# A change to a kernel

A Trainium2 kernel in raw Bass. Each change is traced through the code before it is run; then its result is given, and at the end why.

## The inputs

From the reference program:

~~~python
D_MODEL = 1024
BATCH = 1
SEQ = 512
DEPTH = 2
NORM_EPS = 1e-6
ROPE_BASE = 10000.0
RW_HEADS = 4
RW_HEAD_DIM = 64
RW_DIM = RW_HEADS * RW_HEAD_DIM
RW_DECAY_RANK = 32
RW_A_RANK = 32
RW_V_RANK = 32
RW_GATE_RANK = 64
RW_GN_EPS = 64e-5
RW_IN = 3 * RW_DIM + RW_DECAY_RANK + RW_A_RANK + RW_GATE_RANK
RET_HEADS = 4
RET_HEAD_DIM = 64
RET_DIM = RET_HEADS * RET_HEAD_DIM
RET_CHUNK = 128
RET_IN = 4 * RET_DIM
MLA_HEADS = 8
MLA_NOPE = 64
MLA_ROPE = 32
MLA_V = 64
MLA_Q_RANK = 384
MLA_KV_RANK = 256
MLA_DIM = MLA_HEADS * MLA_V
MLA_IN = MLA_Q_RANK + MLA_KV_RANK + MLA_ROPE
ATTN_BLOCK = 128
IN_DIM = RW_IN + RET_IN + MLA_IN
MIX_DIM = RW_DIM + RET_DIM + MLA_DIM
D_FF = -(-(8 * D_MODEL) // (3 * 256)) * 256
N_EVEN = (DEPTH + 1) // 2
N_ODD = DEPTH // 2
RG_WIDTH = D_MODEL
RG_HEADS = 8
RG_HEAD_DIM = RG_WIDTH // RG_HEADS
RG_CONV = 4
RG_C = 8.0
RG_CONV_LEFT = 2
SC_WIDTH = D_MODEL
SC_CONV = 3
SC_CONV_LEFT = 1
EVEN_IN = 2 * RG_WIDTH + 4 * SC_WIDTH
GLA_HEADS = 4
def setup_inputs(seed=0):
    out = dict(first_inputs(seed))
    for name, value in second_inputs(seed + 1).items():
        if name != "x":
            out[name + "_2"] = value
    return out
def setup_inputs(seed=0):
    import zlib
    import numpy as np
    out = dict(_drawn_inputs(seed))
    spreads = {}
    factors = {'rw_gn_b': 3.125,
     'rw_v0': 28.192,
     'mla_q_norm': 3.71,
     'rg_gate_b_2': 8.0,
     'rw_v1': 6.404,
     'rw_v2': 6.641}
    for name, (base, spread) in spreads.items():
        noise = np.random.default_rng([zlib.crc32(name.encode()), seed]).standard_normal(out[name].shape)
        drawn = base * np.exp(spread * noise) if base else spread * noise
        out[name] = jnp.asarray(drawn.astype(out[name].dtype))
    for name, factor in factors.items():
        out[name] = (out[name] * factor).astype(out[name].dtype)
    return out
~~~

## The kernel

This version passes the check below. Parts that the changes do not touch are left out, as marked.

~~~python
from contextlib import ExitStack
import numpy as np
import concourse.bass as bass
from concourse import mybir
ALU = mybir.AluOpType
ACT = mybir.ActivationFunctionType
F32 = mybir.dt.float32
F32R = mybir.dt.float32r
I32 = mybir.dt.int32
AX_X = mybir.AxisListType.X
P = 128
D = 1024
T = 512
NT = T // P
DT = D // P
DEPTH = 2
EPS = 1e-6
RW_H, RW_HD = 4, 64
RW_DIM = RW_H * RW_HD
RW_HP = RW_DIM // P
RW_PA = 7
RW_GN_EPS = 64e-5
RW_CHUNK = 64
NC = T // RW_CHUNK
HALF_E = float(np.exp(-0.5))
RET_H = 4
MLA_H, MLA_NOPE, MLA_ROPE, MLA_V = 8, 64, 32, 64
MLA_QK = MLA_NOPE + MLA_ROPE
QT, KVT = 3, 2
Q_RANK, KV_RANK = QT * P, KVT * P
MLA_SCALE = MLA_QK ** -0.5
D_FF = 2816
FT = D_FF // P
FH = FT // 2
GLA_H, GLA_DV = 4, 256
GLA_CHUNK = 64
BANKS = 8
SLOTS = 2
SLOT = 2048
NEG = -3.0e38
LEVELS = (2, 4, 8, 16, 32)
GLA_PARTS = ((0, 2), (1, 3), (5,), (4, 6))
PAR = {}
def _par(name, n):
    PAR[name] = (sum(c for _, c in PAR.values()), n)
# ... lines 46 to 55 left out
NPAR = sum(c for _, c in PAR.values())
CON = {}
def _con(name, n):
    CON[name] = (sum(c for _, c in CON.values()), n)
_con("ident", P)
_con("ones", P)
_con("inv_freq", 2)
_con("ones_eps", P)
FIRST_CON = 3 * P + 2
# ... lines 65 to 72 left out
NCON = sum(c for _, c in CON.values())
def constants():
    c = np.zeros((P, NCON), np.float32)
    def put(name, a):
        o, n = CON[name]
        c[:, o:o + n] = a
# ... lines 79 to 81 left out
    put("ident", np.eye(P))
    put("ones", 1.0)
    put("ones_eps", EPS)
    put("ones64", same)
# ... lines 86 to 156 left out
def is_split(name):
    return not name.startswith(("q_up", "kv_up"))
def pack_slabs(x):
    def cols(w, start, n):
        k = w.shape[0] // P
        return np.transpose(w[:, start:start + n].reshape(k, P, n), (1, 0, 2)).reshape(P, k * n)
    def padded(w, start, n, at):
        z = np.zeros((P, w.shape[0] // P, P), np.float32)
        z[:, :, at:at + n] = cols(w, start, n).reshape(P, -1, n)
        return z.reshape(P, -1)
    def tiles(w, *starts):
        return np.concatenate([cols(w, s, P) for s in starts], axis=1)
# ... lines 169 to 213 left out
def pack_gates(x):
    return np.ascontiguousarray(x["rg_gate_w_2"][0].reshape(4, DT, P, P).transpose(2, 1, 0, 3).reshape(P, DT, 4 * P))
def pack_params(x):
    a = np.zeros((P, NPAR), np.float32)
    def put(name, v):
        o, n = PAR[name]
        a[:, o:o + n] = v.reshape(n, P).T
# ... lines 221 to 242 left out
NSMALL = GLR + 2 * T
def pack_small(x):
    a = np.zeros((P, NSMALL), np.float32)
    for l in range(DEPTH):
        o = LORA + l * RW_DIM
        a[0:32, o:o + RW_DIM] = x["rw_w2"][l]
        a[32:64, o:o + RW_DIM] = x["rw_a2"][l]
        a[64:128, o:o + RW_DIM] = x["rw_g2"][l]
    a[:, V1:V1 + 64] = np.transpose(x["rw_v1"][0].reshape(2, P, 32), (1, 0, 2)).reshape(P, 64)
    a[0:32, V2:V2 + RW_DIM] = x["rw_v2"][0]
    for d in range(2):
        a[16 * d:16 * d + 16, GLR + d * T:GLR + (d + 1) * T] = x["gla_w_gate_lr_2"][0, d]
    return a
class Count:
    def __init__(self):
        self.given, self.seen = {}, {}
        self.sem, self.value = None, 0
    def up(self, sem):
        self.given[id(sem)] = self.given.get(id(sem), 0) + 1
        self.sem, self.value = sem, self.given[id(sem)]
        return sem
    def next(self, sem, n=1):
        self.seen[id(sem)] = self.seen.get(id(sem), 0) + n
        return self.seen[id(sem)]
def two_blocks(nc, x_in, pos_in, slabs_in, par_in, small_in, gates_in, con_in, out):
    with ExitStack() as ctx:
        def sb(name, shape, dt=F32):
            return ctx.enter_context(nc.sbuf_tensor(name, shape, dt))
        def sem(name):
            return ctx.enter_context(nc.semaphore(name))
# ... lines 273 to 296 left out
        banks = [ctx.enter_context(nc.psum_tensor(f"bank{i}", [P, T], F32)) for i in range(BANKS)]
        def A(t, n=1):
            return arena[:, t:t + n, :]
        def R(t):
            return arena_split[:, t, :]
        def flat(t, n):
            return arena[:, t:t + n, :].rearrange("p a b -> p (a b)")
        def cst(name):
            o, n = CON[name]
            return con[:, o:o + n]
        def pr(name, m=0):
            o, _ = PAR[name]
            return par[:, o + m:o + m + 1]
# ... lines 310 to 318 left out
        psum_ready, act_released, dve_released = sem("psum_ready"), sem("act_released"), sem("dve_released")
# ... lines 320 to 377 left out
        HN_HIGH, HN_LOW = 31, 39
        MIX_ORDER = (4, 5, 6, 7, 2, 3, 0, 1)
        MIX_HIGH = {4: 33, 5: 34, 6: 35, 7: 36, 2: 31, 3: 32, 0: 25, 1: 26}
        EVEN_ORDER = (8, 9, 10, 11, 12, 13, 14, 0, 1, 2, 3, 4, 5, 6, 15, 7)
        FF_HIGH, FF_LOW = list(range(10, 21)), list(range(21, 31)) + [4]
# ... lines 383 to 386 left out
        def rg_a(d):
            return A((30, 47)[d])[:, 0, :]
        def ring_tile(side, n):
            return side[:, n // 4, n % 4 * T:(n % 4 + 1) * T]
        def gla_t(hd, d, i):
            n = 3 * d + i
            return ring_tile(ring_high_plain, n) if hd % 3 == 2 else A((25, 47)[hd % 3] + n)[:, 0, :]
        def gv(j):
            return flat(8 + 2 * j, 2)
        def gla_state(hd, d, n):
            o = (d * 7 + n - 1) * 256
            if hd % 2:
                return flat(35, 7)[:, o:o + 256]
            return ring_low_plain[:, o // SLOT, o % SLOT:o % SLOT + 256]
        GLA_KT, GLA_PT, GLA_O, GLA_SQ, GLA_DEV = 31, 33, 42, 44, 46
        def gla_mix(m):
            return m // 2 + 4 * (m % 2)
        def finished(key):
            return book[key][0] + 1
        def bank(key):
            return banks[book[key][0] % BANKS]
        def taken(key):
            _, who, count = book[key]
            return released[who], count
        block = ctx.enter_context(nc.Block())
        @block.tensor
        def _(pe):
            cnt = Count()
            def group(key, owner):
                n = len(order)
                if n >= BANKS:
                    _, who, count = book[order[n - BANKS]]
                    pe.wait_ge(released[who], count)
                owned[owner].append(key)
                book[key] = (n, owner, len(owned[owner]))
                order.append(key)
                return banks[n % BANKS]
            def slab(name):
                n = slab_index[name]
                slot = n % SLOTS
                pe.wait_ge(slab_loaded[slot], 16 * (n // SLOTS + 1))
                slab_group[n] = len(order)
                return ring[:, slot, :]
            def split_slab(name):
                slab_group[slab_index[name]] = len(order)
                n = split_index[name]
                pe.wait_ge(slab_split, n + 1)
                return ring_high[:, n % SLOTS, :], ring_low[:, n % SLOTS, :]
            def product(out, weight, right, start, stop):
                pe.matmul(out, weight[0], right[0], start=start, stop=False)
                pe.matmul(out, weight[0], right[1], start=False, stop=False)
                return pe.matmul(out, weight[1], right[0], start=False, stop=stop)
            def split_gemm(key, owner, weights, rights, step=None):
                b = group(key, owner)
                for k, (w, r) in enumerate(zip(weights, rights)):
                    if step:
                        step(k)
                    mm = product(b[:, :], w, r, k == 0, k == len(weights) - 1)
                mm.then_inc(psum_ready, 1)
            def parts(highs, lows):
                return [(R(a), R(b)) for a, b in zip(highs, lows)]
            def split_tiles(pair_of_views, first, kt):
                high, low = pair_of_views
                return [(high[:, first + k * P:first + (k + 1) * P], low[:, first + k * P:first + (k + 1) * P])
                        for k in range(kt)]
            def gemm(key, owner, out_rows, weights, rights, step=None, N=T):
                b = group(key, owner)
                for k, (w, r) in enumerate(zip(weights, rights)):
                    if step:
                        step(k)
                    mm = pe.matmul(b[out_rows, 0:N], w, r, start=(k == 0), stop=(k == len(weights) - 1))
                mm.then_inc(psum_ready, 1)
            hn_parts = parts(range(HN_HIGH, HN_HIGH + DT), range(HN_LOW, HN_LOW + DT))
            rows = slice(0, P)
            def wtiles(view, first, kt, m=P):
                return [view[:, first + k * m:first + (k + 1) * m] for k in range(kt)]
            def pair(name, keys, owners, step=None):
                for n, (key, owner) in enumerate(zip(keys, owners)):
                    split_gemm(key, owner, split_tiles(split_slab(name), n * DT * P, DT), hn_parts,
                               step if n == 0 else None)
            def parts_step(k):
                pe.wait_ge(parts_ready, cnt.next(parts_ready))
            def token_major(out, name, j, start, stop):
                high, low = split_slab(name)
                js = slice(j * P, (j + 1) * P)
                for k in range(DT):
                    ks = slice(k * 256, (k + 1) * 256)
                    mm = product(out, tuple(x[:, js] for x in hn_parts[k]), (high[:, ks], low[:, ks]),
                                 start and k == 0, stop and k == DT - 1)
                return mm
            def norm_sum(tag):
                pe.wait_ge(squares_summed, cnt.next(squares_summed))
                gemm(("ss", tag), "act", rows, [cst("ones")], [A(51)[:, 0, :]])
            def latent_norms(l):
                pe.wait_ge(con_loaded, 16)
                pe.wait_ge(small_loaded, 16)
                pe.wait_ge(latent_squares_ready, cnt.next(latent_squares_ready))
                gemm(("mqs", l), "act", rows, [cst("ones")] * QT, [A(m)[:, 0, :] for m in range(QT)])
                gemm(("mkvs", l), "act", rows, [cst("ones")] * KVT, [A(QT + m)[:, 0, :] for m in range(KVT)])
                gemm(("krot", l), "dve", slice(64, 96), [cst("rot_mla")[64:96, :]], [A(30)[64:96, 0, :]])
            def retention_rope(l):
                for i in range(4):
                    pe.wait_ge(*taken(("rqk", l, i)))
                    gemm(("rrot", l, i), "dve", rows, [cst("rot_ret")], [A(17 + i)[:, 0, :]])
            def low_rank(l, n, r):
                w = small[:, LORA + l * RW_DIM:LORA + (l + 1) * RW_DIM]
                for hp in range(2):
                    gemm(("z", l, n, hp), "act", rows, [w[r, hp * P:(hp + 1) * P]], [A(16)[r, 0, :]])
            def decay_and_rate(l):
                pe.wait_ge(lora_ready, cnt.next(lora_ready))
                low_rank(l, 0, slice(0, 32))
                low_rank(l, 1, slice(32, 64))
            def mla(l):
                q96, k96 = A(0, 8), A(31, 8)
                pe.wait_ge(latent_ready, cnt.next(latent_ready))
                for n in range(2):
                    v = slab(f"q_up{l}_{n}")
                    for i in range(4):
                        hd = 4 * n + i
                        v = slab(f"q_up{l}_{n}")
                        gemm(("q", l, hd), "act", slice(0, MLA_QK), wtiles(v, i * QT * MLA_QK, QT, MLA_QK),
                             [A(25 + k)[:, 0, :] for k in range(QT)])
                lat = [A(28 + k)[:, 0, :] for k in range(KVT)]
                for hd in range(MLA_H):
                    v = slab(f"kv_up{l}")
                    gemm(("kn", l, hd), "act", slice(0, 64), wtiles(v, hd * KVT * 64, KVT, 64), lat)
                    pe.wait_ge(*taken(("q", l, hd)))
                    gemm(("qrot", l, hd), "dve", slice(64, 96), [cst("rot_mla")[64:96, :]], [q96[64:96, hd, :]])
                for j in range(NT):
                    v = slab(f"kv_up{l}")
                    gemm(("vt", l, j), "act", rows, [r[:, j * P:(j + 1) * P] for r in lat],
                         wtiles(v, MLA_H * KVT * 64, KVT, T))
                decay_and_rate(l)
                pe.wait_ge(krope_spread, cnt.next(krope_spread))
                units = [(hd, i) for hd in range(MLA_H) for i in range(NT)]
                for u in range(len(units) + 3):
                    if u < len(units):
                        hd, i = units[u]
                        if i == 0:
                            pe.wait_ge(*taken(("kn", l, hd)))
                            pe.wait_ge(qrope_ready, cnt.next(qrope_ready))
                        gemm(("s", l, u), "act", rows, [q96[0:MLA_QK, hd, i * P:(i + 1) * P]],
                             [k96[0:MLA_QK, hd, 0:(i + 1) * P]], N=(i + 1) * P)
                    if 0 <= u - 2 < len(units):
# ... lines 531 to 533 left out
                        for j in range(units[w][1] + 1):
                            mm = pe.transpose(b[:, j * P:(j + 1) * P], A(47 + w % 3)[:, 0, j * P:(j + 1) * P],
                                              cst("ident"))
                        mm.then_inc(psum_ready, 1)
                    if 0 <= u - 3 < len(units):
# ... lines 539 to 541 left out
                        if w == 0:
                            pe.wait_ge(*taken(("vt", l, NT - 1)))
                        gemm(("pv", l, w), "dve", rows, [A(50 + w % 2)[:, 0, j * P:(j + 1) * P] for j in range(i + 1)],
                             [A(39 + j)[:, 0, hd * 64:(hd + 1) * 64] for j in range(i + 1)], N=64)
                if l:
                    gemm(("vlow", l), "act", slice(0, 32), [small[:, V1 + 32 * k:V1 + 32 * (k + 1)] for k in range(2)],
                         [A(14 + k)[:, 0, :] for k in range(2)])
                pe.wait_ge(kk_square_ready, cnt.next(kk_square_ready))
                for hp in range(2):
                    gemm(("kks", l, hp), "act", rows, [cst("ones64")], [A(hp)[:, 0, :]])
                pe.wait_ge(*taken(("pv", l, len(units) - 1)))
                for m in range(4):
                    b = group(("ot", l, m), "act")
                    for i in range(NT):
                        mm = pe.transpose(b[:, i * P:(i + 1) * P], A(43 + i)[:, 0, m * P:(m + 1) * P], cst("ident"))
                    mm.then_inc(psum_ready, 1)
                if l:
                    pe.wait_ge(*taken(("vlow", l)))
                    for hp in range(2):
                        gemm(("vgate", l, hp), "act", rows, [small[0:32, V2 + hp * P:V2 + (hp + 1) * P]],
                             [A(2)[0:32, 0, :]])
            def retention(l):
                for hp in range(2):
                    if hp == 0:
                        pe.wait_ge(ret_rope_ready, cnt.next(ret_rope_ready))
                    for e in range(2):
                        r = slice(64 * e, 64 * e + 64)
                        for j in range(NT):
                            gemm(("rs", l, 2 * hp + e, j), "dve", rows, [A(19 + hp)[r, 0, j * P:(j + 1) * P]],
                                 [A(17 + hp)[r, 0, j * P:T]], N=T - j * P)
                for hp in range(2):
# ... lines 573 to 585 left out
                for hp in range(2):
                    pe.wait_ge(*taken(("ry", l, hp)))
                    gemm(("rss", l, hp), "act", rows, [cst("ones64")], [A(41 + hp)[:, 0, :]])
            def rwkv(l):
                pe.wait_ge(bonus_product_ready, cnt.next(bonus_product_ready))
                for hp in range(2):
                    gemm(("bonus", l, hp), "dve", rows, [cst("ones64")], [A(37 + hp)[:, 0, :]])
                pe.wait_ge(scan_inputs_ready, cnt.next(scan_inputs_ready))
                pe.wait_ge(values_ready, cnt.next(values_ready))
                for n, src in enumerate((14, 33, 35, 27)):
                    if src == 27:
                        pe.wait_ge(k_carried, cnt.next(k_carried))
                    for hp in range(2):
                        b = group(("tok", l, n, hp), "act")
                        for j in range(NT):
                            mm = pe.transpose(b[:, j * P:(j + 1) * P], A(src + hp)[:, 0, j * P:(j + 1) * P],
                                              cst("ident"))
                        mm.then_inc(psum_ready, 1)
                Af, Bf, Kf, Rf = 33, 29, 12, 10
                def gram(key, owner, left, right, hp, e):
                    b = group(key, owner)
                    r = slice(64 * e, 64 * e + 64)
                    for j in range(NT):
                        mm = pe.matmul(b[:, j * P:(j + 1) * P], A(left + hp)[r, 0, j * P:(j + 1) * P],
                                       A(right + hp)[r, 0, j * P:(j + 1) * P], start=(j == 0), stop=(j == NT - 1))
                    mm.then_inc(psum_ready, 1)
                def tokm(t, j, hd):
                    return flat(t, 2)[:, j * RW_DIM + hd * 64:j * RW_DIM + (hd + 1) * 64]
# ... lines 614 to 678 left out
                def own_scores(n):
                    name, left, hp, e = own[n]
                    gram((name, l, hp, e), "dve", left, Rf, hp, e)
# ... lines 682 to 722 left out
                for hp in range(2):
                    pe.wait_ge(*taken(("y", l, hp)))
                    gemm(("ymean", l, hp), "dve", rows, [cst("ones64")], [A(49 + hp)[:, 0, :]])
                for hp in range(2):
                    pe.wait_ge(y_squares_ready, cnt.next(y_squares_ready))
                    gemm(("yvar", l, hp), "act", rows, [cst("ones64")], [A(51 + hp)[:, 0, :]])
            pe.wait_ge(ones_loaded, 16)
            for l in range(DEPTH):
# ... lines 731 to 754 left out
                def out_weights(m):
                    return split_tiles(split_slab(f"out{l}_{m // 2}"), (m % 2) * DT * P, DT)
# ... lines 757 to 781 left out
            pe.wait_ge(squares_summed, cnt.next(squares_summed))
            gemm(("ss", "even"), "act", rows, [cst("ones"), cst("ones_eps")], [A(46)[:, 0, :], A(51)[:, 0, :]])
            gemm(("ss", "final"), "act", rows, [cst("ones")], [A(51)[:, 0, :]])
            def rg_gates(m):
                if m < 2:
                    pe.wait_ge(first_gates_loaded, 16)
                else:
                    pe.wait_ge(gates_loaded, 16)
                pe.wait_ge(conv_ready, cnt.next(conv_ready))
                for n in range(4):
                    w = A(m)[:, 0, n * P:(n + 1) * P]
                    gemm(("gate_ri", m, n // 2, n % 2), "act", rows, [w], [A(19 + m % 2)[:, 0, :]])
            for m in range(DT):
                pair(f"even_xa_za{m}", [("xa", m), ("za", m)], ["act"] * 2, parts_step if m == 0 else None)
# ... lines 796 to 808 left out
            for m, (bk, w) in enumerate(held):
                for k in EVEN_ORDER[-2:]:
                    if m == 0:
                        parts_step(k)
                    mm = product(bk[:, :], w[k], mix[k], False, k == EVEN_ORDER[-1])
                mm.then_inc(psum_ready, 1)
            for m in range(2, DT):
                w = split_tiles(split_slab(f"even_out{m}"), 0, 2 * DT)
                split_gemm(("eo", m), "act", [w[k] for k in EVEN_ORDER], [mix[k] for k in EVEN_ORDER])
            norm_sum("even_post")
            def square_step(m):
                pe.wait_ge(residual_square_ready, m + 1)
            gemm(("ss", "odd"), "act", rows, [cst("ones")] * DT, [A(m)[:, 0, :] for m in range(DT)], square_step)
            for n in range(4):
                pair(f"odd_qk{n}", [("qk", 2 * n), ("qk", 2 * n + 1)], ["act"] * 2, parts_step if n == 0 else None)
            split_gemm("lr", "act", split_tiles(split_slab("odd_lr"), 0, DT), hn_parts)
            def gla_gates(hd):
                pe.wait_ge(*taken("lr"))
                for d in range(2):
                    gemm(("gz", hd, d), "dve", rows, [small[0:32, GLR + d * T + hd * P:GLR + d * T + (hd + 1) * P]],
                         [A(24)[0:32, 0, :]])
            gla_gates(0)
            gla_gates(1)
            for n in range(4):
                for jj in range(2):
                    b = group(("gv", n, jj), "act")
                    for i in range(2):
                        mm = token_major(b[:, i * 256:(i + 1) * 256], f"odd_v{n}", 2 * jj + i, i == 0, i == 1)
                    slab_group[slab_index[f"odd_v{n}"]] = len(order) - 1
                    mm.then_inc(psum_ready, 1)
            for n in range(4):
                pair(f"odd_r{n}", [("gr", 2 * n), ("gr", 2 * n + 1)], ["act"] * 2)
            def gla_scores(hd):
                pe.wait_ge(gla_inputs_ready, cnt.next(gla_inputs_ready))
                for d in range(2):
                    b = group(("gs", hd, d), "dve")
                    for j in range(NT):
                        js = slice(j * P, (j + 1) * P)
                        mm = pe.matmul(b[:, js], gla_t(hd, d, 2)[:, js], gla_t(hd, d, 1)[:, js], start=(j == 0), stop=(j == NT - 1))
                    mm.then_inc(psum_ready, 1)
                for d in range(2):
                    b = group(("gkt", hd, d), "act")
                    for j in range(NT):
                        js = slice(j * P, (j + 1) * P)
                        mm = pe.transpose(b[:, js], gla_t(hd, d, 0)[:, js], cst("ident"))
                    mm.then_inc(psum_ready, 1)
                for steps in GLA_PARTS:
                    for d in range(2):
                        pe.wait_ge(*taken(("gkt", hd, d)))
                        b = group(("gkv", hd, d, steps), "dve")
                        for i, step in enumerate(steps):
                            c = step if d == 0 else NC - 1 - step
                            j, r = c // 2, slice(64 * (c % 2), 64 * (c % 2) + 64)
                            mm = pe.matmul(b[:, i * 256:(i + 1) * 256], A(GLA_KT + d)[r, 0, j * P:(j + 1) * P],
                                           gv(j)[r, hd * 256:(hd + 1) * 256], start=(i == 0),
                                           stop=(i == len(steps) - 1))
                        mm.then_inc(psum_ready, 1)
            def gla_outputs(hd):
                pe.wait_ge(gla_pt_ready, cnt.next(gla_pt_ready))
                for d in range(2):
                    pe.wait_ge(*taken(("gkv", hd, d, GLA_PARTS[-1])))
                for eh in range(2):
                    b = group(("go", hd, eh), "act")
                    for j in range(NT):
                        js = slice(j * P, (j + 1) * P)
                        pe.matmul(b[:, js], gv(j)[:, hd * 256 + eh * P:hd * 256 + (eh + 1) * P], A(GLA_PT + hd % 2)[:, 0, js],
                                  start=(j == 0), stop=False)
                    for n in range(1, NC):
                        for d in range(2):
                            c = n if d == 0 else NC - 1 - n
                            s = gla_state(hd, d, n)
                            mm = pe.matmul(b[:, c * 64:(c + 1) * 64], s[:, eh * P:(eh + 1) * P],
                                           gla_t(hd, d, 1)[:, c * 64:(c + 1) * 64], start=False,
                                           stop=(n == NC - 1 and d == 1))
                    mm.then_inc(psum_ready, 1)
                for eh in range(2):
                    pe.wait_ge(*taken(("go", hd, eh)))
                gemm(("gss", hd), "act", rows, [cst("ones")] * 2, [A(GLA_SQ + eh)[:, 0, :] for eh in range(2)])
            gla_scores(0)
            gla_gates(2)
            gla_scores(1)
            gla_gates(3)
            gla_outputs(0)
            gla_scores(2)
            gla_outputs(1)
            gla_scores(3)
            gla_outputs(2)
            gla_outputs(3)
            mix = parts([16 + k for k in range(DT)], [gla_mix(k) for k in range(DT)])
            held = []
            for m in range(DT // 2):
                w = split_tiles(split_slab(f"odd_out{m // 2}"), (m % 2) * DT * P, DT)
                bk = group(("oo", m), "act")
                held.append((bk, w))
                for k in range(DT - 2):
                    if m == 0:
                        parts_step(k)
                    product(bk[:, :], w[k], mix[k], k == 0, False)
            for m, (bk, w) in enumerate(held):
                for k in range(DT - 2, DT):
                    if m == 0:
                        parts_step(k)
                    mm = product(bk[:, :], w[k], mix[k], False, k == DT - 1)
                mm.then_inc(psum_ready, 1)
            for m in range(DT // 2, DT):
                split_gemm(("oo", m), "act", split_tiles(split_slab(f"odd_out{m // 2}"), (m % 2) * DT * P, DT), mix)
            norm_sum("odd_post")
        @block.scalar
        def _(act):
            cnt = Count()
            f = act.activation
            def copy_out(key, dst, rows=slice(0, P), n=T, scale=1.0, func=ACT.Copy):
                act.wait_ge(psum_ready, finished(key))
                b = bank(key)
                f(dst, b[rows, 0:n], func, scale=scale).then_inc(cnt.up(act_released), 1)
            def squares(source, arrived):
                for m in range(DT):
                    arrived(m)
                    if m >= 2:
                        act.wait_ge(square_used, cnt.next(square_used))
                    f(A(49 + m % 2)[:, 0, :], source(m), ACT.Square).then_inc(cnt.up(square_ready), 1)
                act.wait_ge(square_used, cnt.next(square_used))
            def deviation(key, t, n, eps=0):
                act.wait_ge(psum_ready, finished(key))
                b = bank(key)
                f(A(t)[:, 0, :], b[:, :], ACT.Sqrt, bias=epsilon[:, eps:eps + 1],
                  scale=1.0 / n).then_inc(cnt.up(act_released), 1)
            splits = []
            def prepare(name):
                for n in range(len(splits), min(split_index[name] + 2, len(split_slabs))):
                    slab, cols = plan[slab_index[split_slabs[n]]]
                    at = slab_index[slab]
                    act.wait_ge(slab_loaded[at % SLOTS], 16 * (at // SLOTS + 1))
                    if n >= SLOTS:
                        act.wait_ge(psum_ready, slab_group[slab_index[split_slabs[n - SLOTS]]] + 1)
                    f(ring_high[:, n % SLOTS, 0:cols], ring[:, at % SLOTS, 0:cols],
                      ACT.Copy).then_inc(cnt.up(slab_high_ready), 1)
                    splits.append(slab)
            def high(dst, src):
                f(R(dst), src, ACT.Copy).then_inc(cnt.up(high_ready), 1)
            def hn_highs():
                for m in range(DT):
                    act.wait_ge(value_ready, cnt.next(value_ready))
                    high(HN_HIGH + m, A(47 + m % 4)[:, 0, :])
            h_tile = lambda m: h[:, m, :]
            act.wait_ge(epsilon_ready, cnt.next(epsilon_ready, 4))
            for l in range(DEPTH):
# ... lines 956 to 982 left out
                prepare(f"in{l}_krope")
                copy_out(("kr", l), A(30)[64:96, 0, :], rows=slice(64, 96))
                act.wait_ge(cnt.sem, cnt.value)
                for m in range(QT + KVT):
# ... lines 987 to 1009 left out
                for hd in range(MLA_H):
                    if hd == 4:
                        act.wait_ge(ret_rope_ready, cnt.next(ret_rope_ready))
                    copy_out(("q", l, hd), A(hd)[0:MLA_QK, 0, :], rows=slice(0, MLA_QK))
                for hd in range(MLA_H):
                    copy_out(("kn", l, hd), A(31 + hd)[0:64, 0, :], rows=slice(0, 64))
                for j in range(NT):
                    copy_out(("vt", l, j), A(39 + j)[:, 0, :])
# ... lines 1018 to 1043 left out
                if l:
                    copy_out(("vlow", l), A(2)[0:32, 0, :], rows=slice(0, 32))
                for hp in range(2):
                    deviation(("kks", l, hp), 31 + hp, 1, 2)
# ... lines 1048 to 1112 left out
                def ff_high(j):
                    act.wait_ge(*taken(("up", l, j)))
                    high(FF_HIGH[j % FH], A(2 + j % 2)[:, 0, :])
# ... lines 1116 to 1182 left out
            def outputs(name, tag, slab_of, base):
                for m in range(DT):
                    prepare(slab_of(m))
                    copy_out((name, m), A(base + m)[:, 0, :])
                    if m >= 2:
                        act.wait_ge(square_used, cnt.next(square_used))
                    act.wait_ge(cnt.sem, cnt.value)
                    f(A(49 + m % 2)[:, 0, :], A(base + m)[:, 0, :], ACT.Square).then_inc(cnt.up(square_ready), 1)
                act.wait_ge(square_used, cnt.next(square_used))
                deviation(("ss", tag), 52, D)
# ... lines 1193 to 1201 left out
            prepare("odd_lr")
            copy_out("lr", A(24)[0:32, 0, :], rows=slice(0, 32))
            def gla_logs(hd):
                for d in range(2):
                    act.wait_ge(gla_min_ready, cnt.next(gla_min_ready))
                    z = gla_t(hd, d, 1)
                    f(z, z, ACT.Exp, scale=-1.0).then_inc(cnt.up(act_done), 1)
                    act.wait_ge(cnt.sem, cnt.value)
                    f(z, z, ACT.Ln, bias=1.0).then_inc(cnt.up(gla_log_ready), 1)
            def gla_exps(hd):
                for d in range(2):
                    act.wait_ge(gla_cum_ready, cnt.next(gla_cum_ready))
                    cum = gla_t(hd, d, 0)
                    end = RW_CHUNK - 1 if d == 0 else 0
                    f(gla_t(hd, d, 1), cum, ACT.Exp, scale=1 / 16.0).then_inc(cnt.up(act_done), 1)
                    f(gla_t(hd, d, 2), cum, ACT.Exp, scale=-1 / 16.0).then_inc(cnt.up(act_done), 1)
                    f(gla_dec[:, hd % 3, d, :], cum.rearrange("p (c t) -> p c t", t=GLA_CHUNK)[:, :, end],
                             ACT.Exp, scale=1 / 16.0).then_inc(cnt.up(gla_exps_ready), 1)
            for n in range(4):
                prepare(f"odd_v{n}")
                if n % 2 == 0:
                    gla_logs(n // 2)
                else:
                    gla_exps(n // 2)
                for jj in range(2):
                    act.wait_ge(psum_ready, finished(("gv", n, jj)))
                    b = bank(("gv", n, jj))
                    dst = A(8 + 4 * jj, 4).rearrange("p (i a) d -> p i (a d)", i=2)
                    f(dst[:, :, n * 256:(n + 1) * 256], b[:, :].rearrange("p (i d) -> p i d", i=2),
                                 ACT.Copy).then_inc(cnt.up(act_released), 1)
            for m in range(8):
                if m < 6:
                    prepare(f"odd_r{m // 2}")
                copy_out(("gr", m), A(16 + m)[:, 0, :], func=ACT.Silu)
            def gla_kt(hd):
                for d in range(2):
                    copy_out(("gkt", hd, d), A(GLA_KT + d)[:, 0, :])
            def gla_out(hd):
                for eh in range(2):
                    act.wait_ge(psum_ready, finished(("go", hd, eh)))
                    b = bank(("go", hd, eh))
                    if hd and eh == 0:
                        act.wait_ge(gla_o_used, cnt.next(gla_o_used))
                    f(A(GLA_O + eh)[:, 0, :], b[:, :], ACT.Copy).then_inc(cnt.up(act_done), 1)
                    f(A(GLA_SQ + eh)[:, 0, :], b[:, :], ACT.Square).then_inc(cnt.up(act_released), 1)
                deviation(("gss", hd), GLA_DEV, GLA_DV)
            def gla_highs(hd):
                act.wait_ge(gla_mix_ready, cnt.next(gla_mix_ready))
                for m in (2 * hd, 2 * hd + 1):
                    high(16 + m, A(gla_mix(m))[:, 0, :])
            gla_kt(0)
            gla_kt(1)
            gla_logs(2)
            gla_exps(2)
            gla_out(0)
            gla_logs(3)
            gla_kt(2)
            gla_exps(3)
            gla_out(1)
            gla_highs(0)
            gla_kt(3)
            gla_out(2)
            gla_highs(1)
            prepare("odd_out0")
            gla_highs(2)
            gla_out(3)
            gla_highs(3)
            outputs("oo", "odd_post", lambda m: f"odd_out{m // 2}", 8)
        @block.vector
        def _(dve):
            cnt = Count()
            tt, stt, ts, cp = dve.tensor_tensor, dve.scalar_tensor_tensor, dve.tensor_scalar, dve.tensor_copy
            MUL, ADD, SUB, MAX, MIN = ALU.mult, ALU.add, ALU.subtract, ALU.max, ALU.min
            def sum_squares(before=None):
                acc = A(51)[:, 0, :]
                for m in range(DT):
                    if before:
                        before(m)
                    dve.wait_ge(square_ready, cnt.next(square_ready))
                    sq = A(49 + m % 2)[:, 0, :]
                    sig = squares_summed if m == DT - 1 else square_used
                    if m:
                        dve.wait_ge(cnt.sem, cnt.value)
                        tt(acc, acc, sq, ADD).then_inc(cnt.up(sig), 1)
                    else:
                        cp(acc, sq).then_inc(cnt.up(sig), 1)
            def invert(key, t):
                dve.wait_ge(*taken(key))
                dve.reciprocal(A(t)[:, 0, :], A(t)[:, 0, :]).then_inc(cnt.up(dve_done), 1)
                dve.wait_ge(cnt.sem, cnt.value)
            splits = []
            def prepare(name):
                for n in range(len(splits), min(split_index[name] + 2, len(split_slabs))):
                    slab, cols = plan[slab_index[split_slabs[n]]]
                    at = slab_index[slab] % SLOTS
                    dve.wait_ge(slab_high_ready, cnt.next(slab_high_ready))
                    tt(ring_low[:, n % SLOTS, 0:cols], ring[:, at, 0:cols], ring_high[:, n % SLOTS, 0:cols].bitcast(F32),
                       SUB).then_inc(cnt.up(slab_split), 1)
                    splits.append(slab)
            def low(dst, src, high):
                dve.wait_ge(high_ready, cnt.next(high_ready))
                tt(R(dst), src, R(high).bitcast(F32), SUB).then_inc(cnt.up(parts_ready), 1)
# ... lines 1304 to 1349 left out
            for l in range(DEPTH):
# ... lines 1351 to 1354 left out
                if l == 0:
                    dve.wait_ge(pos_loaded, 16)
                    dve.wait_ge(ones_loaded, 16)
                    TWO_PI = 2 * np.pi
# ... lines 1359 to 1361 left out
                    MAGIC = 1.5 * 2.0 ** 23
# ... lines 1363 to 1464 left out
                for hp in range(2):
                    dve.wait_ge(*taken(("z", l, 0, hp)))
                    dve.tensor_tensor_scan(A(27 + hp)[:, 0, :], cst("carry"), A(25 + hp)[:, 0, :], 0.0, MUL, ADD).then_inc(cnt.up(dve_done), 1)
                dve.wait_ge(cnt.sem, cnt.value)
                tt(A(25, 2), A(27, 2), A(25, 2), SUB).then_inc(cnt.up(decay_summed), 1)
                for u in range(MLA_H * NT + 3):
                    if u < MLA_H * NT:
# ... lines 1472 to 1474 left out
                        diag = b[:, i * P:(i + 1) * P]
                        tt(diag, diag, cst("causal"), ADD).then_inc(cnt.up(dve_done), 1)
                        dve.wait_ge(cnt.sem, cnt.value)
                        dve.tensor_reduce(stat[:, 0, u:u + 1], b[:, 0:(i + 1) * P], AX_X, MAX).then_inc(cnt.up(dve_done), 1)
# ... lines 1479 to 1500 left out
                def removal_key():
                    for hp in range(2):
                        dve.wait_ge(*taken(("kks", l, hp)))
                        ts(A(31 + hp)[:, 0, :], A(31 + hp)[:, 0, :], 1e-12, None, MAX).then_inc(cnt.up(dve_done), 1)
                    dve.wait_ge(cnt.sem, cnt.value)
                    for hp in range(2):
                        invert(("kks", l, hp), 31 + hp)
                        stt(A(31 + hp)[:, 0, :], k_(hp), pr(f"k_k{l}", hp), A(31 + hp)[:, 0, :], MUL, MUL).then_inc(cnt.up(dve_done), 1)
                def keys():
                    for hp in range(2):
                        a = A(29 + hp)[:, 0, :]
                        dve.wait_ge(*taken(("z", l, 1, hp)))
                        ts(A(37 + hp)[:, 0, :], a, pr(f"k_a{l}", hp), oka[:, l, hp:hp + 1], MUL, ADD).then_inc(cnt.up(dve_done), 1)
                        dve.wait_ge(cnt.sem, cnt.value)
                        tt(k_(hp), k_(hp), A(37 + hp)[:, 0, :], MUL).then_inc(cnt.up(dve_done), 1)
                        tt(a, a, A(31 + hp)[:, 0, :], MUL).then_inc(cnt.up(dve_done), 1)
                        dve.wait_ge(cnt.sem, cnt.value)
                        stt(A(37 + hp)[:, 0, :], r_(hp), pr(f"r_k{l}", hp), k_(hp), MUL, MUL).then_inc(cnt.up(bonus_product_ready if hp else dve_done), 1)
# ... lines 1519 to 1558 left out
                def bc(name):
                    return cst(name)[:, None, :].broadcast_to((P, NT, P))
                def four(ap):
                    return ap.rearrange("p (j t) -> p j t", t=P)
# ... lines 1563 to 1587 left out
                U = A(31, 2).rearrange("p a (j d) -> p (a j) d", d=RW_DIM)
                SA = A(27, 2).rearrange("p a (j d) -> p (a j) d", d=RW_DIM)
                dve.wait_ge(*taken(("U", l, 1)))
                def own_scores(n):
                    hp, e, name, to = n // 4, n // 2 % 2, ("RB", "RK")[n % 2], (17, 21)[n % 2]
                    dve.wait_ge(psum_ready, finished((name, l, hp, e)))
                    b = bank((name, l, hp, e))
                    tt(four(A(to + 2 * hp + e)[:, 0, :]), four(b[:, :]), bc("upper"), MUL).then_inc(cnt.up(dve_released), 1)
# ... lines 1596 to 1648 left out
                def ff_low(j):
                    low(FF_LOW[j % FH], A(2 + j % 2)[:, 0, :], FF_HIGH[j % FH])
# ... lines 1651 to 1733 left out
            def post_norm(tag, gain, signal, slab_of, base):
                sum_squares(lambda m: prepare(slab_of(m)))
                invert(("ss", tag), 52)
                scaled = []
                for m in range(DT + 1):
                    if m < DT:
                        y = A(base + m)[:, 0, :]
                        stt(y, y, pr(gain, m), A(52)[:, 0, :], MUL, MUL).then_inc(cnt.up(dve_done), 1)
                        scaled.append(cnt.value)
                    if m:
                        dve.wait_ge(dve_done, scaled[m - 1])
                        tt(h[:, m - 1, :], h[:, m - 1, :], A(base + m - 1)[:, 0, :], ADD).then_inc(cnt.up(signal), 1)
# ... lines 1746 to 1749 left out
            prepare("odd_lr")
            def gla_inputs(hd):
                for d in range(2):
                    dve.wait_ge(psum_ready, finished(("gz", hd, d)))
                    b = bank(("gz", hd, d))
                    g, z = gla_t(hd, d, 0), gla_t(hd, d, 1)
                    ts(g, b[:, :], pr("b_gate", d * GLA_H + hd), 0.0, ADD, MIN).then_inc(cnt.up(dve_done), 1)
                    ts(z, b[:, :], pr("b_gate", d * GLA_H + hd), 0.0, ADD, MAX).then_inc(cnt.up(dve_released), 1)
                    dve.wait_ge(cnt.sem, cnt.value)
                    tt(z, z, g, SUB).then_inc(cnt.up(gla_min_ready), 1)
            def gla_cum(hd):
                for d in range(2):
                    dve.wait_ge(gla_log_ready, cnt.next(gla_log_ready))
                    g, z, cum = gla_t(hd, d, 0), gla_t(hd, d, 1), gla_t(hd, d, 2)
                    tt(cum, g, z, SUB).then_inc(cnt.up(dve_done), 1)
                    dve.wait_ge(cnt.sem, cnt.value)
                    step = slice(None) if d == 0 else slice(None, None, -1)
                    dve.tensor_tensor_scan(g[:, step], cst("carry"), cum[:, step], 0.0, MUL, ADD).then_inc(cnt.up(gla_cum_ready), 1)
            def gla_decayed(hd):
                for d in range(2):
                    dve.wait_ge(gla_exps_ready, cnt.next(gla_exps_ready))
                    kst, q, k = (gla_t(hd, d, i) for i in range(3))
                    dve.wait_ge(*taken(("qk", 7)))
                    tt(q, q, A(hd)[:, 0, :], MUL).then_inc(cnt.up(dve_done), 1)
                    tt(k, k, A(4 + hd)[:, 0, :], MUL).then_inc(cnt.up(dve_done), 1)
                    dve.wait_ge(cnt.sem, cnt.value)
                    end = gla_dec[:, hd % 3, d, :, None].broadcast_to((P, NC, GLA_CHUNK))
                    ch = lambda ap: ap.rearrange("p (c t) -> p c t", t=GLA_CHUNK)
                    tt(ch(kst), ch(k), end, MUL).then_inc(cnt.up(gla_inputs_ready if d else dve_done), 1)
            def bc4(name):
                return cst(name)[:, None, :].broadcast_to((P, NT, P))
            def gla_states(hd):
                f4 = lambda ap: ap.rearrange("p (j t) -> p j t", t=P)
                pt = A(GLA_PT + hd % 2)[:, 0, :]
                backward = A(47)[:, 0, :] if hd == 3 else ring_tile(ring_high_plain, 6)
                if hd == 0:
                    dve.wait_ge(psum_ready, finished(("gr", 7)))
                dve.wait_ge(psum_ready, finished(("gs", hd, 0)))
                b = bank(("gs", hd, 0))
                tt(f4(pt), f4(b[:, :]), bc4("upper"), MUL).then_inc(cnt.up(dve_released), 1)
                dve.wait_ge(psum_ready, finished(("gs", hd, 1)))
                b = bank(("gs", hd, 1))
                tt(f4(backward), f4(b[:, :]), bc4("lower"), MUL).then_inc(cnt.up(dve_released), 1)
                dve.wait_ge(cnt.sem, cnt.value)
                tt(pt, pt, backward, ADD).then_inc(cnt.up(gla_pt_ready), 1)
                for parts in (GLA_PARTS[0:2], GLA_PARTS[2:4]):
                    kv = {}
                    for steps in parts:
                        for d in range(2):
                            dve.wait_ge(psum_ready, finished(("gkv", hd, d, steps)))
                            b = bank(("gkv", hd, d, steps))
                            for i, step in enumerate(steps):
                                kv[d, step] = b[:, i * 256:(i + 1) * 256], step == steps[-1]
                    for step in sorted({step for steps in parts for step in steps}):
                        dve.wait_ge(cnt.sem, cnt.value)
                        for d in range(2):
                            c = step if d == 0 else NC - 1 - step
                            fresh, last = kv[d, step]
                            new = gla_state(hd, d, step + 1)
                            if step:
                                ins = stt(new, gla_state(hd, d, step), gla_dec[:, hd % 3, d, c:c + 1], fresh, MUL, ADD)
                            else:
                                ins = cp(new, fresh)
                            if last:
                                ins.then_inc(cnt.up(dve_released), 1)
                            else:
                                ins.then_inc(cnt.up(dve_done), 1)
                dve.wait_ge(cnt.sem, cnt.value)
            def gla_gated(hd):
                invert(("gss", hd), GLA_DEV)
                for eh in range(2):
                    o = A(GLA_O + eh)[:, 0, :]
                    stt(o, o, pr("gla_norm", eh), A(GLA_DEV)[:, 0, :], MUL, MUL).then_inc(cnt.up(dve_done), 1)
                dve.wait_ge(cnt.sem, cnt.value)
                for eh in range(2):
                    m = 2 * hd + eh
                    tt(A(gla_mix(m))[:, 0, :], A(GLA_O + eh)[:, 0, :], A(16 + m)[:, 0, :], MUL).then_inc(cnt.up(gla_mix_ready if eh else dve_done), 1)
                dve.wait_ge(cnt.sem, cnt.value)
                cp(stat[:, 0, 0:1], stat[:, 1, 0:1]).then_inc(cnt.up(gla_o_used), 1)
            def gla_lows(hd):
                for m in (2 * hd, 2 * hd + 1):
                    low(gla_mix(m), A(gla_mix(m))[:, 0, :], 16 + m)
            for n in range(4):
                prepare(f"odd_v{n}")
                if n % 2 == 0:
                    gla_inputs(n // 2)
                    gla_cum(n // 2)
                else:
                    gla_decayed(n // 2)
            for m in range(3):
                prepare(f"odd_r{m}")
            gla_states(0)
            gla_inputs(2)
            gla_states(1)
            gla_cum(2)
            gla_decayed(2)
            gla_gated(0)
            gla_inputs(3)
            gla_states(2)
            gla_cum(3)
            gla_decayed(3)
            gla_gated(1)
            gla_lows(0)
            gla_states(3)
            gla_gated(2)
            gla_lows(1)
            prepare("odd_out0")
            gla_lows(2)
            gla_gated(3)
            gla_lows(3)
            post_norm("odd_post", "odd_post", output_ready, lambda m: f"odd_out{m // 2}", 8)
        @block.gpsimd
        def _(pool):
            cnt = Count()
            pool.wait_ge(con_loaded, 16)
            for l in range(DEPTH):
                pool.wait_ge(krope_ready, cnt.next(krope_ready))
                pool.wait_ge(psum_ready, finished(("rv", l, 1)))
                src = A(30)[64:96]
                pool.tensor_copy(A(31, 8)[64:96], src.broadcast_to((32, 8, T))).then_inc(cnt.up(krope_spread), 1)
                pool.wait_ge(cnt.sem, cnt.value)
                v, first, gate = A(14, 2), A(8, 2), A(0, 2)
                pool.wait_ge(shifted_ready, cnt.next(shifted_ready))
                if l:
                    pool.tensor_tensor(first, first, v, ALU.subtract).then_inc(cnt.up(pool_done), 1)
                    pool.wait_ge(*taken(("vgate", l, 1)))
                    pool.wait_ge(cnt.sem, cnt.value)
                    pool.tensor_tensor(first, first, gate, ALU.mult).then_inc(cnt.up(pool_done), 1)
                    pool.wait_ge(cnt.sem, cnt.value)
                    pool.tensor_tensor(v, v, first, ALU.add).then_inc(cnt.up(values_ready), 1)
# ... lines 1880 to 1891 left out
                for hp in range(2):
                    pool.wait_ge(*taken(("L", l, hp, 1)))
                    for n, b in enumerate(LEVELS):
                        if n:
                            pool.wait_ge(psum_ready, finished(("T1", l, hp, n - 1, 1)))
                        mask = cst(f"lower_off{b}")[:, None, :].broadcast_to((P, 2 * NT, P))
                        pool.tensor_tensor(A(19, 2).rearrange("p e (j t) -> p (e j) t", t=P),
                                                  A(17, 2).rearrange("p e (j t) -> p (e j) t", t=P), mask,
# ... lines 1900 to 1933 left out
def kernel(**inputs):
# ... lines 1935 to 1947 left out
    args = [nc.dram_tensor(k, a.shape, mybir.dt.from_np(a.dtype), kind="ExternalInput").ap() for k, a in arrays.items()]
    out = nc.dram_tensor("out", (P, DT, T), F32, kind="ExternalOutput").ap()
# ... lines 1950 to 1954 left out
~~~

## The check

Each version is built for the chip and then run in the instruction-level simulator with its race detector on. The run must end, and the outputs must be finite and agree with the reference within bounds. A version can fail by a data race, a semaphore race, a deadlock, NaN or inf, wrong values, a read of memory that it has not written, or a refusal by the build. The simulator fills memory that was never written with NaN and refuses most reads of bytes that still belong to an earlier tile.

## Change 1, to the kernel above

~~~diff
--- before.py
+++ after.py
@@ -838,6 +838,10 @@
                     mm.then_inc(psum_ready, 1)
             for n in range(4):
                 pair(f"odd_r{n}", [("gr", 2 * n), ("gr", 2 * n + 1)], ["act"] * 2)
+            def gla_squares(hd):
+                for eh in range(2):
+                    pe.wait_ge(*taken(("go", hd, eh)))
+                gemm(("gss", hd), "act", rows, [cst("ones")] * 2, [A(GLA_SQ + eh)[:, 0, :] for eh in range(2)])
             def gla_scores(hd):
                 pe.wait_ge(gla_inputs_ready, cnt.next(gla_inputs_ready))
                 for d in range(2):
@@ -852,6 +856,8 @@
                         js = slice(j * P, (j + 1) * P)
                         mm = pe.transpose(b[:, js], gla_t(hd, d, 0)[:, js], cst("ident"))
                     mm.then_inc(psum_ready, 1)
+                if hd >= 2:
+                    gla_squares(hd - 2)
                 for steps in GLA_PARTS:
                     for d in range(2):
                         pe.wait_ge(*taken(("gkt", hd, d)))
@@ -881,9 +887,6 @@
                                            gla_t(hd, d, 1)[:, c * 64:(c + 1) * 64], start=False,
                                            stop=(n == NC - 1 and d == 1))
                     mm.then_inc(psum_ready, 1)
-                for eh in range(2):
-                    pe.wait_ge(*taken(("go", hd, eh)))
-                gemm(("gss", hd), "act", rows, [cst("ones")] * 2, [A(GLA_SQ + eh)[:, 0, :] for eh in range(2)])
             gla_scores(0)
             gla_gates(2)
             gla_scores(1)
@@ -893,7 +896,9 @@
             gla_outputs(1)
             gla_scores(3)
             gla_outputs(2)
+            gla_squares(2)
             gla_outputs(3)
+            gla_squares(3)
             mix = parts([16 + k for k in range(DT)], [gla_mix(k) for k in range(DT)])
             held = []
             for m in range(DT // 2):
@@ -1244,6 +1249,7 @@
                         act.wait_ge(gla_o_used, cnt.next(gla_o_used))
                     f(A(GLA_O + eh)[:, 0, :], b[:, :], ACT.Copy).then_inc(cnt.up(act_done), 1)
                     f(A(GLA_SQ + eh)[:, 0, :], b[:, :], ACT.Square).then_inc(cnt.up(act_released), 1)
+            def gla_deviation(hd):
                 deviation(("gss", hd), GLA_DEV, GLA_DV)
             def gla_highs(hd):
                 act.wait_ge(gla_mix_ready, cnt.next(gla_mix_ready))
@@ -1254,17 +1260,21 @@
             gla_logs(2)
             gla_exps(2)
             gla_out(0)
+            gla_kt(2)
+            gla_deviation(0)
             gla_logs(3)
-            gla_kt(2)
             gla_exps(3)
             gla_out(1)
+            gla_kt(3)
+            gla_deviation(1)
             gla_highs(0)
-            gla_kt(3)
             gla_out(2)
+            gla_deviation(2)
             gla_highs(1)
             prepare("odd_out0")
             gla_highs(2)
             gla_out(3)
+            gla_deviation(3)
             gla_highs(3)
             outputs("oo", "odd_post", lambda m: f"odd_out{m // 2}", 8)
         @block.vector
@@ -1843,8 +1853,9 @@
             gla_states(1)
             gla_cum(2)
             gla_decayed(2)
+            dve.wait_ge(psum_ready, finished(("go", 0, 1)))
+            gla_inputs(3)
             gla_gated(0)
-            gla_inputs(3)
             gla_states(2)
             gla_cum(3)
             gla_decayed(3)
~~~

### Trace

1. Hunks in order.
 - PE: new `gla_squares(hd)` holds the two `taken(("go", hd, eh))` waits and the `gss` gemm on A(44), A(45).
 - PE `gla_scores`: for hd >= 2, `gla_squares(hd - 2)` sits between the gkt and gkv groups.
 - PE `gla_outputs`: those waits and the gemm are removed.
 - PE tail: `gla_squares(2)` and `gla_squares(3)` follow outputs 2 and 3.
 - ACT: `deviation` leaves `gla_out` and becomes `gla_deviation`, writing A(46).
 - ACT order: out0, kt2, dev0, logs3, exps3, out1, kt3, dev1, highs0, out2, dev2, highs1, prepare, highs2, out3, dev3, highs3.
 - DVE: after `gla_decayed(2)`, a wait on `finished(("go", 0, 1))`, then `gla_inputs(3)`, then `gla_gated(0)`.

2. Are release counts still in owner order? PE's act-owned sequence is gkt0, gkt1, go0, gkt2, gss0, go1, gkt3, gss1, go2, gss2, go3, gss3. ACT releases in exactly that order. DVE-owned: gs0, gkv0, gz2, gs1, gkv1, gz3, gs2, gkv2, gs3, gkv3. DVE runs states0, inputs2, states1, inputs3, states2, states3. Both orders match, so `taken` counts name the right instruction.

3. Do the eight banks cause a cycle? Number groups from gz3 = 0, 1: go0 = 2, 3; gs2 = 4, 5; gkt2 = 6, 7; gss0 = 8; gkv2 = 9–16; go1 = 17, 18; gs3 = 19, 20; gkt3 = 21, 22; gss1 = 23; gkv3 = 24–31; go2 = 32, 33; gss2 = 34; go3 = 35, 36; gss3 = 37. Before them gkv1 = -8 to -1.
 - go0 needs -6 and -5, released in `gla_states(1)`, which precedes the new DVE wait. That wait can therefore be met.
 - gss0 (8) needs gz3's first bank, released by `gla_inputs(3)`. `gla_gated(0)` needs gss0, but inputs3 now precedes it; the move removes that cycle.
 - gkt2 (6, 7) needs -2 and -1, again from states1.

4. Middle trip. gkv2 at 9 needs gz3's second bank; 10, 11 need go0 (ACT out0); 12, 13 need gs2, released at the start of states2; 14, 15 need gkt2 (kt2); 16 needs gss0 (dev0). On ACT, kt2 and dev0 stand before logs3 and exps3, so ACT does not sit waiting for `gla_cum(3)` first. On DVE gated0 precedes states2 and needs only dev0. States2 completes, then cum3, exps3, decayed3.

5. Last trips. go1 needs 9 and 10, released by states2. gs3 and gkt3 need 11–14, also released; their input signal comes from decayed3. out1 waits `gla_o_used` 1 from gated0. gss1 needs 15; ACT kt3 then dev1 serve gkt3 and gss1. DVE gated1 gets gss1; lows0 gets highs0, which needs only gated0's `gla_mix_ready`. States3 then releases gs3, and gkv3 at 31 needs gss1, released. go2 needs 24 and 25; gss2 needs 26; go3 needs 27 and 28; gss3 needs 29: all states3 releases. out2 and out3 use gated1 and gated2. No cycle was found.

6. Can `gla_inputs(3)` overwrite live data? `gla_t(3, d, i)` equals `gla_t(0, d, i)`: A(25) to A(30). Head 0's last PE reader is go0, reading A(26) and A(29); gs0 and gkt0 are earlier. The removed protection was gated0's wait through gss0. The new `dve.wait_ge(psum_ready, finished(("go", 0, 1)))` covers the last go0 matmul; the Trainium skill's TensorE page states that matmuls complete in program order. Closed. `book` is already filled, since the PE body stands earlier.

7. Are the squares and deviations held long enough? A(44), A(45) are rewritten by out1, after `gla_o_used` from gated0, which waited for dev0 and hence gss0. A(42), A(43) are covered by the same signal, and A(46) too, because dev1 follows out1. Heads 2 and 3 repeat this with signals 2 and 3. The gss reads wait for both go releases, which are the Square instructions.

8. kt2 and kt3 move earlier: do they overwrite A(31), A(32) under gkv1 or gkv2? Each `copy_out` waits for its gkt transpose, issued after the previous head's gkv matmuls. Closed by PE completion order.

9. States and PT: states2 rewrites A(33) and `ring_low_plain`, last read by go0; gs2's `finished` follows go0. states3 rewrites A(34), A(35)–A(41) and A(47) after gs3, hence after go1 and gkt1. `prepare("odd_out0")` follows out2, after go2's ring reads; DVE's follows gated2.

10. Operands are unchanged, and part of `prepare`'s slab plan is left out, but its order is not altered. The riskiest access is inputs3's write over head 0's tiles, closed by the go0 wait. The forecast is a pass.

Verdict before the run: it passes the check (chance of passing: 95 in 100).

### Result

The version passed the check.

## Why change 1 passed

A near version deadlocked:

~~~text
DeadlockException: Deadlock detected!
simulate(): machine quiescent with 37 timeline(s) still parked — deadlock:
  core 0 I-10757: parked on SemWait { wait: SyncWait { sync_type: semaphore, id: 119, ant_name: Some("dve_released"), wait_mode: sem_ge_imm, wait_value: Some(475), wait_reg: None }, receive_overhead_ns: 29 }
  core 0 I-13305: parked on SemWait { wait: SyncWait { sync_type: semaphore, id: 117, ant_name: Some("psum_ready"), wait_mode: sem_ge_imm, wait_value: Some(905), wait_reg: None }, receive_overhead_ns: 8 }
[cut]
~~~

From that version to this one:

~~~diff
--- before.py
+++ after.py
@@ -1854,6 +1854,7 @@
             gla_cum(2)
             gla_decayed(2)
+            dve.wait_ge(psum_ready, finished(("go", 0, 1)))
+            gla_inputs(3)
             gla_gated(0)
-            gla_inputs(3)
             gla_states(2)
             gla_cum(3)
~~~

The riskiest place is `gss0`. Moving `gla_squares(0)` behind the `gs2` and `gkt2` groups changes which old group must free its bank. Counting from the two `gz3` groups as 0 and 1, `go0` is 2 and 3, `gs2` is 4 and 5, `gkt2` is 6 and 7, and `gss0` is 8. With eight banks, `group` makes PE wait for group 0, whose release comes from `gla_inputs(3)` on DVE.

In the near version `gla_gated(0)` stands before `gla_inputs(3)`. Its `invert` waits on `taken(("gss", 0))`, so on ACT's deviation, which waits for `gss0` on PE, which waits for `gz3`'s release on DVE. That closes a cycle. The message fits: the wait on `dve_released` 475 is likely PE at `gss0`, and `psum_ready` 905 is likely ACT at the deviation; it names neither.

Here `gla_inputs(3)` runs first. Running it early would expose head 0's tiles, since `hd % 3` gives heads 0 and 3 the same A(25) to A(30). The line `dve.wait_ge(psum_ready, finished(("go", 0, 1)))` holds the write until `go0` has finished reading A(26) and A(29). The rule deciding the deadlock is the code's `n - BANKS` wait; the overwrite rests also on the skill's in-order matmul completion. No run is shown of a version that keeps `gla_inputs(3)` early but lacks that `dve.wait_ge` line.

On a chip. No chip run of this version is shown, and a pass in the simulator leaves that open.

The trace in hindsight. Step 3 decided it: it found that `gss0` takes group 0's bank and that the DVE move removes the cycle. Step 6 then closed the cost of that move. The recount agrees: `gkv2` is 9 to 16, `go1` 17 and 18, `gss1` 23, `gkv3` 24 to 31, `gss3` 37, and the release order of both owners matches. Step 10 set aside the left-out slab plan; the run passed with it. The result settles the open question of later cycles in this schedule, in the simulator.

To carry over. When a PSUM group moves later in PE order, recount which group eight places earlier must be released and check that its releasing instruction does not stand behind a wait on the moved group. If the consumer is moved earlier to break such a cycle, check who still reads the buffers it overwrites.
